# A change to a kernel

A Trainium2 kernel in raw Bass. Each change is traced through the code before it is run; then its result is given, and at the end why.

## The inputs

From the reference program:

~~~python
D_MODEL = 1024
BATCH = 1
SEQ = 1024
DEPTH = 1
DEC_BATCH = 1
DEC_SEQ = 2048
PAST_LEN = 128
N_META = 16
GRID_W = 64
Q_BLOCK = 128
ROPE_THETA = 10000.0
NORM_EPS = 1e-6
GQA_HEADS = 8
GQA_KV_HEADS = 2
GQA_HEAD_DIM = 64
GQA_WIDTH = GQA_HEADS * GQA_HEAD_DIM
MLA_HEADS = 8
MLA_Q_RANK = 256
MLA_KV_RANK = 128
MLA_NOPE_DIM = 64
MLA_ROPE_DIM = 32
MLA_V_DIM = 64
MLA_QK_DIM = MLA_NOPE_DIM + MLA_ROPE_DIM
MLA_WIDTH = MLA_HEADS * MLA_V_DIM
D_MIX = GQA_WIDTH + MLA_WIDTH
IN_SPLITS = (GQA_HEADS * GQA_HEAD_DIM,
             GQA_KV_HEADS * GQA_HEAD_DIM,
             GQA_KV_HEADS * GQA_HEAD_DIM,
             MLA_Q_RANK,
             MLA_KV_RANK,
             MLA_ROPE_DIM)
D_IN = 512 + 128 + 128 + 256 + 128 + 32
IN_SPLIT_POINTS = (512, 640, 768, 1024, 1152)
N_GROUPS = 4
EXPERTS_PER_GROUP = 8
N_EXPERTS = N_GROUPS * EXPERTS_PER_GROUP
TOP_K = 2
D_EXPERT = 256
MOE_BLOCK = 128
kernel_name = "hymba_gqa_mla_hier_moe_encoder"
~~~

The reference program's inputs, by name, type and shape:

~~~text
x_prompt: float32 [1, 1024, 1024]
x_sample: float32 [1, 2048, 1024]
meta_tokens: float32 [16, 1024]
norm_mix_g: float32 [1, 1024]
w_in: float32 [1, 1024, 1184]
gqa_q_norm_g: float32 [1, 64]
gqa_k_norm_g: float32 [1, 64]
mla_q_norm_g: float32 [1, 256]
mla_kv_norm_g: float32 [1, 128]
w_mla_q_up: float32 [1, 256, 768]
w_mla_kv_up: float32 [1, 128, 1024]
gqa_out_norm_g: float32 [1, 512]
mla_out_norm_g: float32 [1, 512]
w_out: float32 [1, 1024, 1024]
norm_ffn_g: float32 [1, 1024]
w_router_group: float32 [1, 1024, 4]
b_router_group: float32 [1, 4]
w_router_expert: float32 [1, 1024, 32]
b_router_expert: float32 [1, 32]
w_expert_gate: float32 [1, 32, 1024, 256]
w_expert_up: float32 [1, 32, 1024, 256]
w_expert_down: float32 [1, 32, 256, 1024]
norm_final_g: float32 [1024]
~~~

## The kernel

This version passes the check below. Parts that the changes do not touch are left out, as marked.

~~~python
import numpy as np
import concourse.bass as bass
from concourse import mybir
from contextlib import ExitStack
F32 = mybir.dt.float32
F32R = mybir.dt.float32r
I32 = mybir.dt.int32
U32 = mybir.dt.uint32
ALU = mybir.AluOpType
ACT = mybir.ActivationFunctionType
AX = mybir.AxisListType
P = 128
D = 1024
KC = D // P
SEQ, DEC_SEQ, META = 1024, 2048, 16
TOK = SEQ + DEC_SEQ
KEYS = TOK + META
TILES = TOK // P
SUP = 4
W = SUP * P
EPS = 1e-6
GH, GKV, GD = 8, 2, 64
MH, QR, KVR, ND, RD, VD = 8, 256, 128, 64, 32, 64
QKD = ND + RD
D_IN = 1184
ZG = 3
ZW = 396
D_PAD = ZG * ZW
ZQ, ZK, ZV, ZCQ, ZCKV, ZKR = 0, 512, 640, 768, 1024, 1152
GSCALE = GD ** -0.5
# ... lines 31 to 38 stand in the diff
BLOCKS_SURE = 2 * TOK // P
assert (2 * TOK + E * (P - 1)) // P < BLOCKS
def stage_project(nc, t):
    BT = 2
    BW = BT * P
    ROUNDS = TILES // (2 * BT)
    TR = 1056
    with ExitStack() as ctx:
        def sb(name, shape, dt=F32):
            return ctx.enter_context(nc.sbuf_tensor("a_" + name, shape, dt))
        def ps(name, shape):
            return ctx.enter_context(nc.psum_tensor("a_" + name, shape, F32))
        def sem(name):
            return ctx.enter_context(nc.semaphore("a_" + name))
        w_hi = sb("w_hi", [P, KC, D_PAD], F32R)
        w_lo = sb("w_lo", [P, KC, D_PAD], F32R)
# ... lines 55 to 57 left out
        ident = sb("ident", [P, P])
# ... lines 59 to 80 left out
        tA = sb("tA", [P, 4, GD])
# ... lines 82 to 89 stand in the diff
        vst_m = sb("vst_m", [P, BT, MH, VC])
        SIZES = [("qk_hi", 2 * 5 * BW), ("qk_lo", 2 * 5 * BW), ("mk_hi", 4 * BW), ("mk_lo", 4 * BW),
# ... lines 92 to 94 left out
        at = {}
# ... lines 96 to 100 left out
        mk_hi, mk_lo, qn_hi, qn_lo = [at[n].rearrange("p (a n) -> p a n", a=4) for n in ("mk_hi", "mk_lo", "qn_hi", "qn_lo")]
        qr_hi, qr_lo = [at[n].rearrange("p (a n) -> p a n", a=2) for n in ("qr_hi", "qr_lo")]
        trin = at["trin"].rearrange("p (s n) -> p s n", s=2)
        w_raw = stage[:, 0:KC * D_PAD].rearrange("p (c n) -> p c n", c=KC)
        psX = ps("psX", [P, 2, 512])
# ... lines 106 to 125 left out
        stored_m = sem("stored_m")
# ... lines 127 to 133 stand in the diff
            if B is None:
# ... lines 135 to 141 stand in the diff
            return [(1, 1), (0, 0), (0, 1), (1, 0)][k]
# ... lines 143 to 154 left out
        def _(sp):
# ... lines 156 to 159 left out
            def load_tab(T, s):
# ... lines 161 to 167 stand in the diff
                    p = slice(2 * kv * GD, 2 * kv * GD + 2 * GD)
                    out += [(t["KGH"][p, kc].rearrange("(d r) n -> r d n", d=2),
# ... lines 170 to 209 stand in the diff
                sp.wait_ge(tr_done, U + 1)
                sp.sem_inc(carrier, 1)
                sp.wait_ge(v_copied, U + 1)
                sp.sem_inc(carrier, 1)
# ... lines 214 to 280 left out
        def wait_stored_m(engine, B):
            if B is not None:
                engine.wait_ge(stored_m, 16 * META_M + 16 * STORES_M * B)
        @block.gpsimd
        def _(pool):
# ... lines 286 to 300 stand in the diff
                    T = 4 * g + 1 + k
# ... lines 302 to 309 left out
        def _(act):
# ... lines 311 to 345 left out
            def mla_out(B):
                units = FIRST if B is None else FULL
                wait_stored_m(act, B)
                for u, (kind, j) in enumerate(units):
# ... lines 350 to 354 left out
                    pair = slice(2 * j, 2 * j + 2)
                    if kind == "n":
                        nc.scalar.activation(qn_hi[:, pair, :].bitcast(F32R), two, ACT.Copy, scale=MSCALE).then_inc(mla_a, 1)
                    elif kind == "k" and B is None:
                        nc.scalar.activation(mk_hi[:, pair, P:P + META].bitcast(F32R), two[:, :, 0:META], ACT.Copy).then_inc(mla_a, 1)
                    elif kind == "k":
# ... lines 361 to 367 stand in the diff
            x_stats(0, 0)
# ... lines 369 to 398 left out
        def _(dve):
# ... lines 400 to 459 left out
            def mla_out(B):
# ... lines 461 to 465 left out
                for u, (kind, j) in enumerate(units):
# ... lines 467 to 469 left out
                    dve.wait_ge(mla_psum, past(B, "vknrs") + u + 1)
                    if kind in BY_ACT:
# ... lines 472 to 483 stand in the diff
                    elif kind == "n":
                        i = nc.vector.scalar_tensor_tensor(qn_lo[:, pair, :].bitcast(F32R), two, MSCALE, qn_hi[:, pair, :],
# ... lines 486 to 491 left out
            def mla_rope_out():
# ... lines 493 to 497 left out
                nc.vector.tensor_tensor(qr_lo[:, :, :].bitcast(F32R), qr_lo[:, :, :], qr_hi[:, :, :],
# ... lines 499 to 504 stand in the diff
            dve.wait_ge(setup, 16 * 6)
# ... lines 506 to 606 left out
def stage_attend(nc, t, mix, mix_loaded):
    with ExitStack() as ctx:
        def sb(name, shape, dt=F32):
            return ctx.enter_context(nc.sbuf_tensor("b_" + name, shape, dt))
        def ps(name, shape):
# ... lines 612 to 645 stand in the diff
        acc = ps("acc", [P, W])
        psO = ps("psO", [P, 2, W])
        psT = ps("psT", [P, 512])
# ... lines 649 to 651 left out
        ld_s = [sem("sample_loaded0"), sem("sample_loaded1")]
        ld_p = [sem("prompt_loaded0"), sem("prompt_loaded1")]
        s_psum = sem("s_psum")
# ... lines 655 to 660 stand in the diff
        ot_ready = sem("ot_ready")
# ... lines 662 to 665 left out
        m_psum = sem("m_psum")
        m_free = sem("m_free")
        nmx_ready = sem("nmx_ready")
        row_made = sem("row_made")
        row_loaded = sem("row_loaded")
        pool_carrier = sem("pool_carrier")
# ... lines 672 to 678 stand in the diff
                for c, (kc, kn, vc) in enumerate(ch):
                    ITEMS.append((qc, kc, kn, vc, c == 0, c == len(ch) - 1))
                BLOCKS_END.append((len(ITEMS) - 1, qc))
        NI = len(ITEMS)
        NB = len(BLOCKS_END)
# ... lines 684 to 694 stand in the diff
        UNIT_AT = {}
        calm = [j for j in range(R, R + SPAN) if j - 7 not in END_OF and ITEMS[j - DEN_LAG][2] != META]
# ... lines 697 to 721 stand in the diff
        def o_store(engine, h, b):
            engine.wait_ge(o_ready, h * NB + b + 3)
            if engine is not nc.scalar:
                engine.sem_inc(carrier, 1)
            qc = BLOCKS_END[b][1]
            engine.dma_start(t["O"].rearrange("(j p) c -> p j c", p=P)[:, qc // P:qc // P + SUP, bass.ds(h * VD, VD)],
                             ost[:, b % 2, :, :]).then_inc(o_stored[b % 2], 16)
        def over_heads(engine, head):
            def pair(i, lasts):
# ... lines 731 to 742 stand in the diff
                if part == "s":
                    q, k, sm = slice(SEQ, TOK), slice(SAMPLE, KT), ld_s[s]
                else:
                    q, k, sm = slice(0, SEQ), slice(0, SAMPLE), ld_p[s]
                def dma(dst, src):
                    sp.dma_start(dst.bitcast(F32), src).then_inc(sm, 16)
                if gqa:
# ... lines 750 to 756 left out
                    vh = i
                else:
# ... lines 759 to 764 left out
                    dma(k0[s][0:ND, k], t["KMH"][rk, k])
                    dma(k0[s][ND:QKD + 1, k], t["KRH"][:, k])
# ... lines 767 to 779 stand in the diff
                sp.dma_start(dst.bitcast(F32).rearrange("o (a b) -> o a b", b=P), nmxT[:, :].bitcast(F32)).then_inc(row_loaded, 16)
                sp.wait_ge(row_loaded, 16 * n + 16)
                sp.sem_inc(carrier, 1)
            sp.dma_start(ident[:, :], t["ident"]).then_inc(ident_loaded, 16)
            sp.wait_ge(cleared, 1)
            for s in range(2):
                load(s, 0, s, True, "s")
# ... lines 787 to 793 stand in the diff
                    return
                more = not isinstance(h, int) or h + 2 < HEADS
                kind = gqa if not isinstance(h, int) else h + 2 < GH
# ... lines 797 to 800 left out
                if more:
                    sp.wait_ge(pv_done, h * NI + NI + NP)
                    sp.sem_inc(carrier, 1)
                    load(h + 2, i + 1, s, kind, "p")
                o_store(sp, h, NB - 1)
            over_heads(sp, head)
# ... lines 807 to 840 stand in the diff
                for name in ("U2", "H2"):
                    act.dma_start(t[name][0:P, c * 256:c * 256 + 256], zeros[:, :]).then_inc(cleared_rows, 16)
# ... lines 843 to 848 stand in the diff
                        o_store(act, h, END_OF[j - 9])
                if not last:
# ... lines 851 to 857 left out
            for b in range(2):
                act.wait_ge(o_stored[b], 16 * (HEADS * NB // 2 + 1))
            act.wait_ge(cleared_rows, 2 * 16 * (D // 256))
# ... lines 861 to 880 stand in the diff
                dve.wait_ge(den_done, (h - GH) * NI + j + NP)
# ... lines 882 to 888 stand in the diff
# ... lines 889 to 892 left out
# ... lines 893 to 907 stand in the diff
                    dve.wait_ge(row_loaded, 16 * n)
                nc.vector.tensor_copy(nmxT[:, :], psT[0:TILES, 0:P])
# ... lines 910 to 931 left out
            nc.vector.tensor_tensor(pair_id[:, :], ident[:, 0:VD], ident[:, VD:2 * VD], ALU.add)
            nc.vector.memset(p_hi[:, :, :].bitcast(F32), 0.0)
# ... lines 934 to 944 stand in the diff
            finish(0)
            row(0, 0)
            dve.sem_inc(den_done, NP)
# ... lines 948 to 969 left out
        def _(pe):
            def qk(h, s, gqa, j):
                qc, kc, kn, _, _, _ = ITEMS[j]
# ... lines 973 to 980 left out
            def pv_hi(h, s, gqa, j):
                _, _, kn, vc, first, _ = ITEMS[j]
                b = BLOCK_OF[j]
# ... lines 984 to 992 stand in the diff
                else:
                    nc.tensor.matmul(psO[:, b % 2, :], v[s][:, vc, BOTH], p, start=first, stop=False)
            def pv_lo(h, s, gqa, j):
# ... lines 996 to 1004 stand in the diff
# ... lines 1005 to 1007 left out
                    i.then_inc(pv_done, 1)
                    return
# ... lines 1010 to 1023 stand in the diff
                nc.tensor.transpose(psT[0:TILES, 0:P], nmx[:, :], ident[:, :]).then_inc(t_psum, 1)
            def o_turn(h, b, u, gqa):
                pe.wait_ge(ot_ready, h * NB + b + 3)
                pe.wait_ge(t_free, u + 1)
                if not gqa:
                    pe.wait_ge(den_done, (h - GH) * NI + BLOCKS_END[b][0] + 1 + NP)
                for c in range(SUP):
                    cc = slice(c * P, c * P + P)
                    if gqa:
# ... lines 1033 to 1039 stand in the diff
            pe.sem_inc(o_ready, 2)
            pe.sem_inc(m_free, MB)
            pe.sem_inc(ot_ready, 2)
            pe.sem_inc(t_free, 1)
# ... lines 1044 to 1052 stand in the diff
                qk(0, 0, True, j)
# ... lines 1054 to 1056 left out
                    pv_lo(0, 0, True, j - LO_LAG)
# ... lines 1058 to 1064 stand in the diff
                i1 = i + s
                for j in range(R, NI):
                    qk(h, s, gqa, j)
# ... lines 1068 to 1073 stand in the diff
                    for u in units[1:]:
                        unit_of(h, i1, s, nxt, u)
# ... lines 1076 to 1080 left out
                for j in range(R):
# ... lines 1082 to 1089 left out
                    elif not last:
                        pv_lo(h + 1, 1 - s, nxt, j - LO_LAG)
# ... lines 1092 to 1098 stand in the diff
            return ctx.enter_context(nc.sbuf_tensor("c_" + name, shape, dt))
        def ps(name, shape):
            return ctx.enter_context(nc.psum_tensor("c_" + name, shape, F32))
        def sem(name):
# ... lines 1103 to 1111 stand in the diff
        b_r = sb("b_r", [NR, 1])
# ... lines 1113 to 1132 left out
        psY = ps("psY", [P, 2, 512])
# ... lines 1134 to 1140 stand in the diff
        x_loaded = [sem("x_loaded0"), sem("x_loaded1")]
        ostd_ready, orr_ready, os_ready = sem("ostd_ready"), sem("orr_ready"), sem("os_ready")
        oT_psum, oT_ready, hi_ready, lo_ready = sem("oT_psum"), sem("oT_ready"), sem("hi_ready"), sem("lo_ready")
# ... lines 1144 to 1164 left out
        def _(sp):
            def load_o(T, s):
                sp.dma_start(o[:, s, :], t["O"][bass.ds(T * P, P), :]).then_inc(o_loaded[s], 16)
            def load_x(T, s):
# ... lines 1169 to 1175 stand in the diff
            sp.dma_start(g_ffn[:, :], t["g_ffn"]).then_inc(small_loaded, 16)
# ... lines 1177 to 1197 left out
        def _(act):
# ... lines 1199 to 1217 left out
            def h_stats(T, s):
# ... lines 1219 to 1221 left out
                act.drain()
# ... lines 1223 to 1231 stand in the diff
            act.wait_ge(eps_ready, 1)
# ... lines 1233 to 1247 left out
        def _(dve):
# ... lines 1249 to 1281 left out
            def l_out(T):
                dve.wait_ge(l_psum, T + 1)
# ... lines 1284 to 1290 stand in the diff
            dve.drain()
            dve.wait_ge(mix_loaded, 16 * len(MIX_PARTS))
# ... lines 1293 to 1398 left out
        def sb(name, shape, dt=F32):
            return ctx.enter_context(nc.sbuf_tensor("r_" + name, shape, dt))
        def sem(name):
            return ctx.enter_context(nc.semaphore("r_" + name))
# ... lines 1403 to 1407 left out
        ones = sb("ones", [P, P])
        tok = sb("tok", [P, N])
        cols = sb("cols", [P, P])
# ... lines 1411 to 1432 left out
        both = sb("both", [P, N * E])
        total = sb("total", [P, N * E])
        before = sb("before", [P, N + 1, E])
# ... lines 1436 to 1439 left out
        base = sb("base", [P, N * E])
# ... lines 1441 to 1458 left out
        psT = ctx.enter_context(nc.psum_tensor("r_psT", [P, 2, 512], F32))
# ... lines 1460 to 1626 left out
        def sb(name, shape, dt=F32):
            return ctx.enter_context(nc.sbuf_tensor("e_" + name, shape, dt))
        def ps(name, shape):
            return ctx.enter_context(nc.psum_tensor("e_" + name, shape, F32))
        def sem(name):
            return ctx.enter_context(nc.semaphore("e_" + name))
        HC = DE // P
        HK = KC // 2
        ident = sb("ident", [P, P])
# ... lines 1636 to 1648 left out
        psX = ps("psX", [P, 2, 512])
# ... lines 1650 to 1665 left out
        carrier, pool_carrier = sem("carrier"), sem("pool_carrier")
# ... lines 1667 to 1871 left out
def stage_combine(nc, t):
    with ExitStack() as ctx:
        def sb(name, shape, dt=F32):
            return ctx.enter_context(nc.sbuf_tensor("f_" + name, shape, dt))
        def sem(name):
            return ctx.enter_context(nc.semaphore("f_" + name))
# ... lines 1878 to 1948 left out
def layouts(i):
# ... lines 1950 to 1952 left out
    rows = lambda a: np.broadcast_to(a, (P,) + a.shape)
    meta = np.zeros((P, D), f)
# ... lines 1955 to 1967 left out
        return np.repeat(co, 2, axis=1), np.stack([-si, si], axis=2).reshape(len(pr), rot)
# ... lines 1969 to 1972 left out
    cm, sm = angles(pr, pc, RD)
    rope_rows = np.concatenate([cg, sg, cm, sm], axis=1)
    rope_cols = np.stack([np.tile(a.T * f(MSCALE), (P // RD, 1))[:, P:] for a in (cm, sm)])
# ... lines 1976 to 1982 stand in the diff
        "w_vup": kv[:, :, ND:].reshape(KVR, MH * VD),
# ... lines 1984 to 1997 left out
SCRATCH = {
# ... lines 1999 to 2009 stand in the diff
# ... lines 2010 to 2019 left out
~~~

## The check

Each version is built for the chip and then run in the instruction-level simulator with its race detector on. The run must end, and the outputs must be finite and agree with the reference within bounds. A version can fail by a data race, a semaphore race, a deadlock, NaN or inf, wrong values, a read of memory that it has not written, or a refusal by the build. The simulator fills memory that was never written with NaN and refuses most reads of bytes that still belong to an earlier tile.

## Change 1, to the kernel above

~~~diff
--- before.py
+++ after.py
@@ -31,8 +31,7 @@
 MSCALE = QKD ** -0.5
 PAIRS = GH // 2
 NV = PAIRS + MH
-VC = 2 * VD
-KCOLS = KEYS + META
+VC = VD + 1
 G, EPG, E = 4, 8, 32
 DE = 256
 BLOCKS = 80
@@ -82,8 +81,8 @@
         qn = sb("qn", [P, 640])
         qs = sb("qs", [P, 640])
         kr_tmp = sb("kr_tmp", [P, 2 * RD])
-        kr = sb("kr", [P, 2, BW], F32R)
-        kr_hi, kr_lo = kr[0:RD + 1], kr[64:64 + RD]
+        kr_hi = sb("kr_hi", [RD + 1, 2, BW], F32R)
+        kr_lo = sb("kr_lo", [RD, 2, BW], F32R)
         cqT = sb("cqT", [P, 2, BW])
         ckvT = sb("ckvT", [P, BW])
         vst_g = sb("vst_g", [P, 2, BT, PAIRS, VC])
@@ -127,7 +126,7 @@
         carrier, pool_carrier = sem("carrier"), sem("pool_carrier")
         FULL = [("v", 0), ("v", 1), ("k", 0), ("k", 1), ("n", 0), ("n", 1), ("r", 0), ("s", 0)]
         FIRST = [("v", 1), ("k", 0), ("k", 1)]
-        BY_ACT, BY_DVE = "vkn", "vknrs"
+        BY_ACT, BY_DVE = "vkn", "knrs"
         def count(units, kinds):
             return sum(kind in kinds for kind, _ in units)
         def past(B, kinds):
@@ -135,7 +134,7 @@
                 return 0
             return count(FIRST, kinds) + B * count(FULL, kinds)
         STORES_T, STORES_M = 9, 7
-        META_T, META_M = 13, 5
+        META_T, META_M = 7, 3
         LAST = TILES
         block = ctx.enter_context(nc.Block())
         def place(k):
@@ -161,7 +160,11 @@
                 sp.dma_start(tab[:, s, :], t["rope_rows"][bass.ds(T * P, P), :]).then_inc(tab_loaded[s], 16)
             def load_cols(B):
                 sp.dma_start(colc[:, :, :], t["rope_cols"].rearrange("k p n -> p k n")[:, :, bass.ds(B * BW, BW)]).then_inc(col_loaded, 16)
-            def keys_t(b, c, n, kc):
+            def store_t(B, b):
+                meta = B is None
+                c = slice(P, P + META) if meta else slice(0, BW)
+                n = META if meta else BW
+                kc = bass.ds(0, META) if meta else bass.ds(B * BW + META, BW)
                 out = []
                 for kv in range(GKV):
                     r = slice(GD * kv, GD * kv + GD)
@@ -170,40 +173,35 @@
                              qk_hi[r, b, 4, c].unsqueeze(1).broadcast_to([GD, 2, n])),
                             (t["KGL"][2 * kv:2 * kv + 2, 0:GD, kc].rearrange("d r n -> r d n"),
                              qk_lo[r, b, 4, c].unsqueeze(1).broadcast_to([GD, 2, n]))]
-                return out + [(t["KRH"][:, kc], kr_hi[:, b, c].bitcast(F32)), (t["KRL"][:, kc], kr_lo[:, b, c].bitcast(F32))]
-            def keys_m(c, kc):
-                return [(t[name].rearrange("(j p) n -> p j n", p=P)[:, :, kc], tile[:, :, c])
-                        for name, tile in (("KMH", mk_hi), ("KML", mk_lo))]
-            def store_t(B, b):
+                out += [(t["KRH"][:, kc], kr_hi[:, b, c].bitcast(F32)), (t["KRL"][:, kc], kr_lo[:, b, c].bitcast(F32))]
                 g = slice(0, PAIRS * VC)
-                if B is None:
-                    c = slice(P, P + META)
-                    out = keys_t(b, c, META, bass.ds(0, META)) + keys_t(b, c, META, bass.ds(META + TOK, META))
-                    out += [(t["V"][bass.ds(0, META), g], vst_g[0:META, b, 1, :, :].rearrange("p h c -> p (h c)"))]
+                if meta:
+                    out += [(t["V"][kc, g], vst_g[0:META, b, 1, :, :].rearrange("p h c -> p (h c)"))]
                 else:
-                    kc, qc = bass.ds(B * BW + META, BW), bass.ds(B * BW, BW)
-                    out = keys_t(b, slice(0, BW), BW, kc)
+                    qc = bass.ds(B * BW, BW)
                     out += [(t["QGH"].rearrange("(j p) n -> p j n", p=P)[:, :, qc], qk_hi[:, b, 0:4, :]),
                             (t["QGL"].rearrange("(j p) n -> p j n", p=P)[:, :, qc], qk_lo[:, b, 0:4, :]),
                             (t["V"][kc, g].rearrange("(j p) c -> p j c", p=P),
                              vst_g[:, b, :, :, :].rearrange("p j h c -> p j (h c)"))]
-                assert len(out) == (META_T if B is None else STORES_T)
+                assert len(out) == (META_T if meta else STORES_T)
                 for o, i in out:
                     sp.dma_start(o, i).then_inc(stored_t[b], 16)
             def store_m(B):
+                meta = B is None
+                c = slice(P, P + META) if meta else slice(0, BW)
+                kc = bass.ds(0, META) if meta else bass.ds(B * BW + META, BW)
+                out = [(t[name].rearrange("(j p) n -> p j n", p=P)[:, :, kc], tile[:, :, c])
+                       for name, tile in (("KMH", mk_hi), ("KML", mk_lo))]
                 g = slice(PAIRS * VC, NV * VC)
-                if B is None:
-                    c = slice(P, P + META)
-                    out = keys_m(c, bass.ds(0, META)) + keys_m(c, bass.ds(META + TOK, META))
-                    out += [(t["V"][bass.ds(0, META), g], vst_m[0:META, 1, :, :].rearrange("p h c -> p (h c)"))]
+                if meta:
+                    out += [(t["V"][kc, g], vst_m[0:META, 1, :, :].rearrange("p h c -> p (h c)"))]
                 else:
-                    kc, qc = bass.ds(B * BW + META, BW), bass.ds(B * BW, BW)
-                    out = keys_m(slice(0, BW), kc)
+                    qc = bass.ds(B * BW, BW)
                     out += [(t[name].rearrange("(j p) n -> p j n", p=P)[:, :, qc], tile[:, :, :])
                             for name, tile in (("QNH", qn_hi), ("QNL", qn_lo), ("QRH", qr_hi), ("QRL", qr_lo))]
                     out += [(t["V"][kc, g].rearrange("(j p) c -> p j c", p=P),
                              vst_m[:, :, :, :].rearrange("p j h c -> p j (h c)"))]
-                assert len(out) == (META_M if B is None else STORES_M)
+                assert len(out) == (META_M if meta else STORES_M)
                 for o, i in out:
                     sp.dma_start(o, i).then_inc(stored_m, 16)
             def batch_t(U, B, b):
@@ -286,15 +284,13 @@
             def v_copy(T, s, b, j):
                 pool.wait_ge(z_ready, 3 * T + 2)
                 pool.sem_inc(pool_carrier, 1)
-                src = z[:, s, ZV:ZCQ].rearrange("p (h c) -> p h c", c=VD)
                 for copy in range(2):
-                    nc.gpsimd.tensor_copy(vst_g[:, b, j, copy:PAIRS:2, VD:VC].bitcast(F32R), src)
-                pool.drain()
-                for copy in range(2):
-                    i = nc.gpsimd.tensor_tensor(vst_g[:, b, j, copy:PAIRS:2, 0:VD].bitcast(F32R), src,
-                                                vst_g[:, b, j, copy:PAIRS:2, VD:VC], ALU.subtract)
+                    i = nc.gpsimd.tensor_copy(vst_g[:, b, j, copy:PAIRS:2, 0:VD],
+                                              z[:, s, ZV:ZCQ].rearrange("p (h c) -> p h c", c=VD))
                 i.then_inc(v_copied, 1)
             pool.sem_inc(stored_t[0], 16)
+            nc.gpsimd.memset(vst_g[:, :, :, :, :], 1.0)
+            pool.drain()
             v_copy(0, 0, 1, 1)
             def body(g, first, last):
                 for k in range(4):
@@ -361,7 +357,7 @@
                         nc.scalar.activation(mk_hi[:, pair, :].bitcast(F32R), two, ACT.Copy).then_inc(mla_a, 1)
                     else:
                         r = META if B is None else P
-                        nc.scalar.activation(vst_m[0:r, j, :, VD:VC].bitcast(F32R),
+                        nc.scalar.activation(vst_m[0:r, j, :, 0:VD],
                                              bank[0:r, :].rearrange("p (h c) -> p h c", c=VD), ACT.Copy).then_inc(mla_a, 1)
             act.wait_ge(consts, 1)
             xt_round(0, 0)
@@ -472,12 +468,7 @@
                         dve.wait_ge(mla_a, acts)
                     two = psX[:, u % 2, :].rearrange("p (a n) -> p a n", a=2)
                     pair = slice(2 * j, 2 * j + 2)
-                    if kind == "v":
-                        r = META if B is None else P
-                        i = nc.vector.tensor_tensor(vst_m[0:r, j, :, 0:VD].bitcast(F32R),
-                                                    psX[0:r, u % 2, :].rearrange("p (h c) -> p h c", c=VD),
-                                                    vst_m[0:r, j, :, VD:VC], ALU.subtract)
-                    elif kind == "k":
+                    if kind == "k":
                         c = slice(P, P + META) if B is None else slice(0, BW)
                         src = two[:, :, 0:META] if B is None else two
                         i = nc.vector.tensor_tensor(mk_lo[:, pair, c].bitcast(F32R), src, mk_hi[:, pair, c], ALU.subtract)
@@ -499,6 +490,7 @@
                                         ALU.subtract).then_inc(mla_rope, 1)
             nc.vector.memset(eps[:, :], EPS).then_inc(consts, 1)
             nc.vector.memset(kr_hi[RD:RD + 1, :, :].bitcast(F32), 1.0)
+            nc.vector.memset(vst_m[:, :, :, :], 1.0)
             dve.drain()
             xt_lo(0, 0)
             x_rstd(0, 0)
@@ -612,34 +604,34 @@
             return ctx.enter_context(nc.psum_tensor("b_" + name, shape, F32))
         def sem(name):
             return ctx.enter_context(nc.semaphore("b_" + name))
-        PROMPT, SAMPLE, META_S = META, META + SEQ, META + TOK
-        KT = KCOLS
+        PROMPT, SAMPLE = META, META + SEQ
+        KT = KEYS
         q0 = [sb(f"q0_{s}", [P, TOK], F32R) for s in range(2)]
         q1 = [sb(f"q1_{s}", [P, TOK], F32R) for s in range(2)]
         k0 = [sb(f"k0_{s}", [P, KT], F32R) for s in range(2)]
         k1 = [sb(f"k1_{s}", [P, KT], F32R) for s in range(2)]
-        v = [sb(f"v_{s}", [P, TILES, VC + 1], F32R) for s in range(2)]
-        v_meta = [sb(f"v_meta_{s}", [P, VC + 1], F32R) for s in range(2)]
-        REST, ROUNDED, BOTH = slice(0, VD), slice(VD, VC + 1), slice(0, VC)
+        v = [sb(f"v_{s}", [P, TILES, 2 * VD + 1], F32R) for s in range(2)]
+        v_raw = sb("v_raw", [P, TILES + 1, VD])
+        v_meta = [sb(f"v_meta_{s}", [P, 2 * VD + 1], F32R) for s in range(2)]
+        REST, HIGH, ROUNDED, BOTH = slice(0, VD), slice(VD, 2 * VD), slice(VD, 2 * VD + 1), slice(0, 2 * VD)
         M_HI, M_LO = slice(0, META), slice(32, 32 + META)
         ident = sb("ident", [P, P])
         pair_id = sb("pair_id", [P, VD])
         ones = sb("ones", [P, 1])
         zeros = sb("zeros", [P, 256])
-        NP = 6
+        NP = 5
         MB = 2
         prob = sb("prob", [P, NP, W])
         p_hi = sb("p_hi", [P, NP, W], F32R)
         p_lo = sb("p_lo", [P, NP, W], F32R)
         oT = sb("oT", [P, 2, W])
-        accS = sb("accS", [P, 2, W])
+        accS = sb("accS", [P, W])
         rden = sb("rden", [P, SUP])
         ost = sb("ost", [P, 2, SUP, VD])
-        CUT_S, CUT_P = [414, 414, 412, 412, 412], [348, 346, 346]
-        assert sum(CUT_S) == META + DEC_SEQ and sum(CUT_P) == META + SEQ
-        mx_s = sb("mx_s", [P, DEC_SEQ // P, len(CUT_S)])
-        mx_p = sb("mx_p", [P, SEQ // P, len(CUT_P)])
+        mx_s = sb("mx_s", [P, DEC_SEQ // P, 4])
+        mx_p = sb("mx_p", [P, SEQ // P, 2])
         nmx = sb("nmx", [P, TILES])
+        nmx_m = sb("nmx_m", [P, TILES])
         nmxT = sb("nmxT", [TILES, P], F32R)
         psS = ps("psS", [P, 2, W])
         psM = ps("psM", [P, MB, 512])
@@ -655,6 +647,7 @@
         p_ready = sem("p_ready")
         lo_ready = sem("lo_ready")
         lo_ready_dve = sem("lo_ready_dve")
+        v_rounded, v_ready = sem("v_rounded"), sem("v_ready")
         den_done = sem("den_done")
         meta_lo_ready = sem("meta_lo_ready")
         pv_done = sem("pv_done")
@@ -672,7 +665,7 @@
         carrier = sem("carrier")
         ITEMS = []
         BLOCKS_END = []
-        for base, n, k_at, meta_at in ((SEQ, DEC_SEQ, SAMPLE, META_S), (0, SEQ, PROMPT, 0)):
+        for base, n, k_at, meta_at in ((SEQ, DEC_SEQ, SAMPLE, 0), (0, SEQ, PROMPT, 0)):
             for qc in range(base, base + n, W):
                 ch = [(k_at + c * P, P, (base + c * P) // P) for c in range(n // P)]
                 ch.insert(1, (meta_at, META, TILES))
@@ -684,11 +677,10 @@
         END_OF = {j: b for b, (j, _) in enumerate(BLOCKS_END)}
         SAMPLE_LAST = BLOCKS_END[DEC_SEQ // W - 1][0]
         BLOCK_OF = [sum(e < j for e, _ in BLOCKS_END) for j in range(NI)]
-        UNITS = []
-        for first, tiles, at, cuts in ((SEQ // P, DEC_SEQ // P, SAMPLE, CUT_S), (0, SEQ // P, 0, CUT_P)):
-            for i in range(tiles):
-                UNITS += [(first + i, at + sum(cuts[:u]), cuts[u], u) for u in range(len(cuts))]
+        UNITS = [(SEQ // P + i, SAMPLE + u * 512, u) for i in range(DEC_SEQ // P) for u in range(4)]
+        UNITS += [(i, PROMPT + u * 512, u) for i in range(SEQ // P) for u in range(2)]
         NU = len(UNITS)
+        NM = NU + 1
         R = 6
         HI_LAG, LO_LAG, SPLIT_LAG, DEN_LAG = 2, 4, 2, 3
         SPAN = 70
@@ -697,25 +689,35 @@
         for u in range(NU):
             UNIT_AT.setdefault(calm[u * len(calm) // NU], []).append(u)
         FINISH_AT, ROW_AT = R + SPAN, R + SPAN + 3
+        POOL_EVERY = 8
+        V_AT = {16: slice(8, 16), 22: slice(16, 24), 40: slice(0, 8)}
         META_ITEM = [kn == META for _, _, kn, _, _, _ in ITEMS]
         NKEY = META_ITEM.count(False)
+        ON_POOL = [j for j in range(24, NI - 3) if j % POOL_EVERY == 0 and not META_ITEM[j]]
+        POOL_GQA, DVE_GQA = len(ON_POOL), NKEY - len(ON_POOL)
+        def on_pool(gqa, j):
+            return not gqa or j in ON_POOL
         def rest_of(h, j, gqa):
             n = META_ITEM[:j].count(False) + 1
-            return (lo_ready_dve, h * NKEY + n) if gqa else (lo_ready, (h - GH) * NKEY + n)
+            if not gqa:
+                return lo_ready, GH * POOL_GQA + (h - GH) * NKEY + n
+            before = sum(k < j for k in ON_POOL)
+            if j in ON_POOL:
+                return lo_ready, h * POOL_GQA + before + 1
+            return lo_ready_dve, h * DVE_GQA + n - before
         NUSE = NB + 1
         ROW_USE = sum(j + 6 < ROW_AT for j, _ in BLOCKS_END)
         assert all(j + 7 != ROW_AT for j, _ in BLOCKS_END)
         HEADS = GH + MH
         def loads_seen(i, gqa, part):
-            per_gqa, per_mla = (7, 9) if part == "s" else (9, 11)
+            per_gqa, per_mla = (7, 9) if part == "s" else (8, 10)
             if gqa:
                 return 16 * per_gqa * (i + 1)
             return 16 * per_mla * (i + 1) - 16 * (per_mla - per_gqa) * (GH // 2)
-        def slot_of(s, j):
-            return (s * NI + j) % NP
-        def reuse(s, j):
-            back = 2 * NI % NP
-            return back if s == 0 and j < back else NP
+        def slot_of(h, j):
+            return (h * NI + j) % NP
+        def bank_of(n, u):
+            return (n * NM + u) % MB
         def use(h, b, last):
             return h * NUSE + 1 + b + (1 if b >= ROW_USE and not last else 0)
         block = ctx.enter_context(nc.Block())
@@ -731,12 +733,11 @@
                 for s in range(2):
                     gqa, nxt, last = lasts[s]
                     head(2 * i + s, i, s, gqa, nxt, last)
-            with engine.Fori(0, GH // 2 - 1) as i:
-                pair(i, [(True, True, False)] * 2)
-            pair(GH // 2 - 1, [(True, True, False), (True, False, False)])
-            with engine.Fori(GH // 2, HEADS // 2 - 1) as i:
-                pair(i, [(False, False, False)] * 2)
-            pair(HEADS // 2 - 1, [(False, False, False), (False, None, True)])
+            for i in range(HEADS // 2):
+                lasts = []
+                for h in (2 * i, 2 * i + 1):
+                    lasts.append((h < GH, h + 1 < GH if h + 1 < HEADS else None, h + 1 == HEADS))
+                pair(i, lasts)
         @block.sync
         def _(sp):
             def load(h, i, s, gqa, part):
@@ -767,13 +768,17 @@
                     dma(k1[s][0:ND, k], t["KML"][rk, k])
                     dma(k1[s][ND:QKD, k], t["KRL"][:, k])
                     vh = m + PAIRS
-                vcol = bass.ds(vh * VC, VC)
+                vcol = bass.ds(vh * VC, VD)
+                if h > 0:
+                    sp.wait_ge(v_ready, 2 * h - (1 if part == "s" else 0))
+                    sp.sem_inc(carrier, 1)
                 if part == "s":
-                    dma(v[s][:, SEQ // P:TILES, BOTH], t["V"][META + SEQ:KEYS, vcol].rearrange("(c p) d -> p c d", p=P))
+                    sp.dma_start(v_raw[:, SEQ // P:TILES, :],
+                                 t["V"][META + SEQ:KEYS, vcol].rearrange("(c p) d -> p c d", p=P)).then_inc(sm, 16)
                 else:
-                    dma(v[s][:, 0:SEQ // P, BOTH], t["V"][META:META + SEQ, vcol].rearrange("(c p) d -> p c d", p=P))
-                    for rows in (M_HI, M_LO):
-                        dma(v_meta[s][rows, BOTH], t["V"][0:META, vcol])
+                    sp.dma_start(v_raw[:, 0:SEQ // P, :],
+                                 t["V"][META:META + SEQ, vcol].rearrange("(c p) d -> p c d", p=P)).then_inc(sm, 16)
+                    sp.dma_start(v_raw[0:META, TILES, :], t["V"][0:META, vcol]).then_inc(sm, 16)
             def row(n, s, gqa):
                 sp.wait_ge(row_made, n + 1)
                 dst = q1[s][GD:GD + 1, :] if gqa else q0[s][QKD:QKD + 1, :]
@@ -787,7 +792,9 @@
                 load(s, 0, s, True, "p")
             row(0, 0, True)
             for name in MIX_PARTS:
-                src = t["w_out"].rearrange("(p c) n -> p c n", c=KC)[:, 0:KC // 2, :] if name == "w_out" else t[name]
+                src = t[name]
+                if name == "w_out":
+                    src = src.rearrange("(p c) n -> p c n", c=KC)
                 sp.dma_start(mix[name], src).then_inc(mix_loaded, 16)
             def head(h, i, s, gqa, nxt, last):
                 if last:
@@ -807,34 +814,66 @@
         @block.gpsimd
         def _(pool):
             def remainder(h, s, gqa, j):
-                if gqa or META_ITEM[j]:
+                if META_ITEM[j] or not on_pool(gqa, j):
                     return
-                slot = slot_of(s, j)
+                slot = slot_of(h, j)
                 pool.wait_ge(p_ready, h * NI + j + 3)
                 nc.gpsimd.tensor_tensor(p_lo[:, slot, :], prob[:, slot, :], p_hi[:, slot, :].bitcast(F32),
                                         ALU.subtract).then_inc(lo_ready, 1)
+            def v_rest(n, c):
+                s = n % 2
+                if c.start == SEQ // P:
+                    pool.wait_ge(v_rounded, 3 * n + 1)
+                elif c.start > 0:
+                    pool.wait_ge(v_rounded, 3 * n + 2)
+                else:
+                    pool.wait_ge(v_rounded, 3 * n + 3)
+                m = nc.gpsimd.tensor_tensor(v[s][:, c, REST], v_raw[:, c, :], v[s][:, c, HIGH].bitcast(F32), ALU.subtract)
+                if c.start == 0:
+                    for rows in (M_HI, M_LO):
+                        m = nc.gpsimd.tensor_tensor(v_meta[s][rows, REST], v_raw[M_HI, TILES, :],
+                                                    v_meta[s][M_HI, HIGH].bitcast(F32), ALU.subtract)
+                    pool.drain()
+                if c.stop == TILES or c.start == 0:
+                    m.then_inc(v_ready, 1)
             pool.wait_ge(cleared, 1)
+            for c in V_AT.values():
+                v_rest(0, c)
             def head(h, i, s, gqa, nxt, last):
                 for j in range(NI):
                     remainder(h, s, gqa, j)
+                    if not last and j in V_AT:
+                        v_rest(h + 1, V_AT[j])
             over_heads(pool, head)
         @block.scalar
         def _(act):
             def exp(h, s, gqa, j):
                 _, _, kn, _, _, _ = ITEMS[j]
                 act.wait_ge(s_psum, h * NI + j + 1)
-                act.wait_ge(pv_done, h * NI + j + 1 + NP - reuse(s, j))
+                act.wait_ge(pv_done, h * NI + j + 1)
                 if not gqa:
-                    act.wait_ge(den_done, (h - GH) * NI + j + 1 + NP - reuse(s, j))
-                slot = slot_of(s, j)
+                    act.wait_ge(den_done, (h - GH) * NI + j + 1)
+                slot = slot_of(h, j)
                 nc.scalar.activation(p_hi[0:kn, slot, :], psS[0:kn, j % 2, :], ACT.Exp)
                 nc.scalar.activation(prob[0:kn, slot, :], psS[0:kn, j % 2, :], ACT.Exp).then_inc(p_ready, 1)
             def o_out(h, b, gqa):
                 r = VD + 1 if gqa else P
                 act.wait_ge(pv_done, h * NI + BLOCKS_END[b][0] + 1 + NP)
                 nc.scalar.activation(oT[0:r, b % 2, :], psO[0:r, b % 2, :], ACT.Copy).then_inc(ot_ready, 1)
+            def v_round(n, i, gqa, c):
+                s = n % 2
+                if c.start == SEQ // P:
+                    act.wait_ge(ld_s[s], loads_seen(i, gqa, "s"))
+                if c.start == 0:
+                    act.wait_ge(ld_p[s], loads_seen(i, gqa, "p"))
+                    for rows in (M_HI, M_LO):
+                        nc.scalar.activation(v_meta[s][rows, HIGH], v_raw[M_HI, TILES, :], ACT.Copy)
+                    act.drain()
+                nc.scalar.activation(v[s][:, c, HIGH], v_raw[:, c, :], ACT.Copy).then_inc(v_rounded, 1)
             act.sem_inc(pv_done, NP)
             act.wait_ge(cleared, 1)
+            for c in V_AT.values():
+                v_round(0, 0, True, c)
             for j in range(R):
                 exp(0, 0, True, j)
             for c in range(D // 256):
@@ -843,6 +882,8 @@
             def head(h, i, s, gqa, nxt, last):
                 for j in range(R, NI):
                     exp(h, s, gqa, j)
+                    if not last and j + 3 in V_AT:
+                        v_round(h + 1, i + s, nxt, V_AT[j + 3])
                     if j - 5 in END_OF:
                         o_out(h, END_OF[j - 5], gqa)
                     if j - 9 in END_OF:
@@ -861,20 +902,22 @@
         @block.vector
         def _(dve):
             def meta_rest(h, s, j):
-                slot = slot_of(s, j)
+                slot = slot_of(h, j)
                 nc.vector.tensor_tensor(p_hi[M_LO, slot, :], prob[M_HI, slot, :], p_hi[M_HI, slot, :].bitcast(F32),
                                         ALU.subtract).then_inc(meta_lo_ready, 1)
             def split(h, s, j):
+                if on_pool(True, j) and not META_ITEM[j]:
+                    return
                 dve.wait_ge(p_ready, h * NI + j + 3)
                 if META_ITEM[j]:
                     meta_rest(h, s, j)
                     return
-                slot = slot_of(s, j)
+                slot = slot_of(h, j)
                 nc.vector.tensor_tensor(p_lo[:, slot, :], prob[:, slot, :], p_hi[:, slot, :].bitcast(F32),
                                         ALU.subtract).then_inc(lo_ready_dve, 1)
             def den_add(h, s, j):
                 _, _, kn, _, first, last = ITEMS[j]
-                slot = slot_of(s, j)
+                slot = slot_of(h, j)
                 dve.wait_ge(p_ready, h * NI + j + 3)
                 if META_ITEM[j]:
                     meta_rest(h, s, j)
@@ -882,7 +925,7 @@
                 if first:
                     m = nc.vector.tensor_copy(acc[:, :], prob[:, slot, :])
                 else:
-                    out = accS[:, BLOCK_OF[j] % 2, :] if last else acc[0:kn, :]
+                    out = accS[:, :] if last else acc[0:kn, :]
                     m = nc.vector.tensor_tensor(out, acc[0:kn, :], prob[0:kn, slot, :], ALU.add)
                 m.then_inc(den_done, 1)
             def follow(h, s, gqa, j):
@@ -893,15 +936,19 @@
             def lag(gqa):
                 return SPLIT_LAG if gqa else DEN_LAG
             def unit(n, u):
-                q, _, n_keys, g = UNITS[u]
-                dve.wait_ge(m_psum, n * NU + u + 1)
+                q, _, g = UNITS[u]
+                dve.wait_ge(m_psum, n * NM + u + 1)
                 dst = mx_s[:, q - SEQ // P, g:g + 1] if q >= SEQ // P else mx_p[:, q, g:g + 1]
-                nc.vector.tensor_reduce(dst, psM[:, u % MB, 0:n_keys], AX.X, ALU.max).then_inc(m_free, 1)
+                nc.vector.tensor_reduce(dst, psM[:, bank_of(n, u), :], AX.X, ALU.max).then_inc(m_free, 1)
             def finish(n):
+                dve.wait_ge(m_psum, n * NM + NM)
+                nc.vector.tensor_reduce(nmx_m[:, :], psM[:, bank_of(n, NU), 0:TILES * META].rearrange("p (a b) -> p a b", b=META),
+                                        AX.X, ALU.max, negate=True).then_inc(m_free, 1)
                 dve.drain()
                 nc.vector.tensor_reduce(nmx[:, SEQ // P:], mx_s[:, :, :], AX.X, ALU.max, negate=True)
                 nc.vector.tensor_reduce(nmx[:, 0:SEQ // P], mx_p[:, :, :], AX.X, ALU.max, negate=True)
-                dve.drain().then_inc(nmx_ready, 1)
+                dve.drain()
+                nc.vector.tensor_tensor(nmx[:, :], nmx[:, :], nmx_m[:, :], ALU.min).then_inc(nmx_ready, 1)
             def row(n, u):
                 dve.wait_ge(t_psum, u + 1)
                 if not isinstance(n, int) or n > 0:
@@ -934,11 +981,11 @@
             nc.vector.memset(p_lo[:, :, :].bitcast(F32), 0.0)
             for s in range(2):
                 nc.vector.memset(v_meta[s][:, BOTH].bitcast(F32), 0.0)
-                nc.vector.memset(v_meta[s][:, VC:VC + 1].bitcast(F32), 0.0)
+                nc.vector.memset(v_meta[s][:, 2 * VD:2 * VD + 1].bitcast(F32), 0.0)
                 dve.drain()
                 for rows in (M_HI, M_LO):
-                    nc.vector.memset(v_meta[s][rows, VC:VC + 1].bitcast(F32), 1.0)
-                nc.vector.memset(v[s][:, :, VC:VC + 1].bitcast(F32), 1.0)
+                    nc.vector.memset(v_meta[s][rows, 2 * VD:2 * VD + 1].bitcast(F32), 1.0)
+                nc.vector.memset(v[s][:, :, 2 * VD:2 * VD + 1].bitcast(F32), 1.0)
             dve.drain().then_inc(cleared, 1)
             for u in range(NU):
                 unit(0, u)
@@ -984,9 +1031,11 @@
                 if kn == META:
                     return
                 pe.wait_ge(p_ready, h * NI + j + 3)
+                if j == 0:
+                    pe.wait_ge(v_ready, 2 * h + 1)
                 if first:
                     pe.wait_ge(ot_ready, h * NB + b + 1)
-                p = p_hi[:, slot_of(s, j), :]
+                p = p_hi[:, slot_of(h, j), :]
                 if gqa:
                     nc.tensor.matmul(psO[0:VD + 1, b % 2, :], v[s][:, vc, ROUNDED], p, start=first, stop=False)
                     nc.tensor.matmul(psO[0:VD, b % 2, :], v[s][:, vc, REST], p, start=False, stop=False)
@@ -996,9 +1045,11 @@
                 _, _, kn, vc, _, last = ITEMS[j]
                 b = BLOCK_OF[j]
                 if kn == META:
+                    if b == 0:
+                        pe.wait_ge(v_ready, 2 * h + 2)
                     pe.wait_ge(p_ready, h * NI + j + 3)
                     pe.wait_ge(meta_lo_ready, h * NB + b + 1)
-                    slot = slot_of(s, j)
+                    slot = slot_of(h, j)
                     if gqa:
                         nc.tensor.matmul(psO[0:VD, b % 2, :], v_meta[s][M_HI, REST], p_hi[M_HI, slot, :], start=False, stop=False)
                         i = nc.tensor.matmul(psO[0:VD + 1, b % 2, :], v_meta[s][0:48, ROUNDED], p_hi[0:48, slot, :],
@@ -1010,14 +1061,21 @@
                 ready, n = rest_of(h, j, gqa)
                 pe.wait_ge(ready, n)
                 r, cols = (VD + 1, ROUNDED) if gqa else (P, BOTH)
-                nc.tensor.matmul(psO[0:r, b % 2, :], v[s][:, vc, cols], p_lo[:, slot_of(s, j), :],
+                nc.tensor.matmul(psO[0:r, b % 2, :], v[s][:, vc, cols], p_lo[:, slot_of(h, j), :],
                                  start=False, stop=last).then_inc(pv_done, 1)
             def unit(n, s, gqa, u):
-                q, kc, kn, _ = UNITS[u]
-                pe.wait_ge(m_free, n * NU + u + 1)
+                q, kc, _ = UNITS[u]
+                pe.wait_ge(m_free, n * NM + u + 1)
                 r = P if gqa else QKD
-                nc.tensor.matmul(psM[:, u % MB, 0:kn], q0[s][0:r, q * P:q * P + P], k0[s][0:r, kc:kc + kn],
+                nc.tensor.matmul(psM[:, bank_of(n, u), :], q0[s][0:r, q * P:q * P + P], k0[s][0:r, kc:kc + 512],
                                  start=True, stop=True).then_inc(m_psum, 1)
+            def meta(n, s, gqa):
+                pe.wait_ge(m_free, n * NM + NM)
+                r = P if gqa else QKD
+                for q in range(TILES):
+                    m = nc.tensor.matmul(psM[:, bank_of(n, NU), q * META:q * META + META], q0[s][0:r, q * P:q * P + P],
+                                         k0[s][0:r, 0:META], start=True, stop=True)
+                m.then_inc(m_psum, 1)
             def row(n, u):
                 pe.wait_ge(nmx_ready, n + 1)
                 pe.wait_ge(t_free, u + 1)
@@ -1033,7 +1091,7 @@
                         m = nc.tensor.transpose(psT[:, c * (VD + 1):(c + 1) * (VD + 1)], oT[0:VD + 1, b % 2, cc], ident[0:VD + 1, 0:VD + 1])
                     else:
                         nc.tensor.matmul(psT[:, c * VD:c * VD + VD], oT[:, b % 2, cc], pair_id[:, :], start=True, stop=True)
-                        m = nc.tensor.matmul(psT[:, SUP * VD + c:SUP * VD + c + 1], accS[:, b % 2, cc], ones[:, :],
+                        m = nc.tensor.matmul(psT[:, SUP * VD + c:SUP * VD + c + 1], accS[:, cc], ones[:, :],
                                              start=True, stop=True)
                 m.then_inc(t_psum, 1)
             pe.sem_inc(p_ready, 2)
@@ -1044,9 +1102,10 @@
             pe.wait_ge(ident_loaded, 16)
             pe.wait_ge(ld_s[0], loads_seen(0, True, "s"))
             for u in range(NU):
-                if UNITS[u][0] == 0 and UNITS[u][3] == 0:
+                if UNITS[u][0] == 0 and UNITS[u][2] == 0:
                     pe.wait_ge(ld_p[0], loads_seen(0, True, "p"))
                 unit(0, 0, True, u)
+            meta(0, 0, True)
             row(0, 0)
             pe.wait_ge(row_loaded, 16)
             for j in range(R):
@@ -1058,7 +1117,7 @@
             def unit_of(h, i1, s, nxt, u):
                 if u == 0:
                     pe.wait_ge(ld_s[1 - s], loads_seen(i1, nxt, "s"))
-                if UNITS[u][0] == 0 and UNITS[u][3] == 0:
+                if UNITS[u][0] == 0 and UNITS[u][2] == 0:
                     pe.wait_ge(ld_p[1 - s], loads_seen(i1, nxt, "p"))
                 unit(h + 1, 1 - s, nxt, u)
             def head(h, i, s, gqa, nxt, last):
@@ -1068,6 +1127,8 @@
                     units = () if last else UNIT_AT.get(j, ())
                     for u in units[:1]:
                         unit_of(h, i1, s, nxt, u)
+                    if not last and j == FINISH_AT:
+                        meta(h + 1, 1 - s, nxt)
                     if not last and j == ROW_AT:
                         row(h + 1, h * NUSE + 1 + ROW_USE)
                     pv_hi(h, s, gqa, j - HI_LAG)
@@ -1092,7 +1153,7 @@
                 o_turn(h, NB - 1, use(h, NB - 1, last), gqa)
             over_heads(pe, head)
 MIX_PARTS = ("w_out", "g_out", "ident")
-MIX_SHAPES = ([P, KC // 2, D], [P, KC], [P, P])
+MIX_SHAPES = ([P, KC, D], [P, KC], [P, P])
 def stage_mix_out(nc, t, logits, mix, mix_loaded):
     with ExitStack() as ctx:
         def sb(name, shape, dt=F32):
@@ -1103,9 +1164,7 @@
             return ctx.enter_context(nc.semaphore("c_" + name))
         NR = G + E
         H = D // 2
-        w_first, g_out, ident = [mix[name] for name in MIX_PARTS]
-        w_second = sb("w_second", [P, KC // 2, D])
-        w_raw = [(w_first, w_second)[c // (KC // 2)][:, c % (KC // 2), :] for c in range(KC)]
+        w_raw, g_out, ident = [mix[name] for name in MIX_PARTS]
         w_hi = sb("w_hi", [P, KC, D], F32R)
         w_lo = sb("w_lo", [P, KC, D], F32R)
         w_r = sb("w_r", [P, KC, NR])
@@ -1134,7 +1193,7 @@
         psU = ps("psU", [P, 2, 512])
         psR = ps("psR", [NR, 512])
         psL = ps("psL", [P, 512])
-        small_loaded, second_loaded = sem("small_loaded"), sem("second_loaded")
+        small_loaded = sem("small_loaded")
         w_hi_ready, w_lo_ready = sem("w_hi_ready"), sem("w_lo_ready")
         eps_ready = sem("eps_ready")
         o_loaded = [sem("o_loaded0"), sem("o_loaded1")]
@@ -1169,7 +1228,6 @@
                 sp.dma_start(x[:, s, :], t["xall"][bass.ds(T * P + P, P), :]).then_inc(x_loaded[s], 16)
             load_o(0, 0)
             load_o(1, 1)
-            sp.dma_start(w_second[:, :, :], t["w_out"].rearrange("(p c) n -> p c n", c=KC)[:, KC // 2:KC, :]).then_inc(second_loaded, 16)
             load_x(0, 0)
             sp.dma_start(w_r[:, :, :], t["w_r"].rearrange("(p c) n -> p c n", c=KC)).then_inc(small_loaded, 16)
             sp.dma_start(b_r[:, :], t["b_r"]).then_inc(small_loaded, 16)
@@ -1223,9 +1281,7 @@
                 nc.scalar.activation(hstd[:, s:s + 1], hss[:, s:s + 1], ACT.Sqrt, scale=1.0 / D,
                                      bias=eps[:, 0:1]).then_inc(hstd_ready, 1)
             def w_round(c):
-                if c == KC // 2:
-                    act.wait_ge(second_loaded, 16)
-                nc.scalar.activation(w_hi[:, c, :], w_raw[c], ACT.Copy).then_inc(w_hi_ready, 1)
+                nc.scalar.activation(w_hi[:, c, :], w_raw[:, c, :], ACT.Copy).then_inc(w_hi_ready, 1)
             act.wait_ge(mix_loaded, 16 * len(MIX_PARTS))
             for c in range(2):
                 w_round(c)
@@ -1284,7 +1340,7 @@
                 nc.vector.tensor_copy(logits[:, bass.ds(T * NR, NR)], psL[:, 0:NR]).then_inc(l_ready, 1)
             def w_rest(c):
                 dve.wait_ge(w_hi_ready, c + 1)
-                nc.vector.tensor_tensor(w_lo[:, c, :], w_raw[c], w_hi[:, c, :].bitcast(F32),
+                nc.vector.tensor_tensor(w_lo[:, c, :], w_raw[:, c, :], w_hi[:, c, :].bitcast(F32),
                                         ALU.subtract).then_inc(w_lo_ready, 1)
             nc.vector.memset(lg[:, :], 0.0)
             nc.vector.memset(eps[:, :], EPS).then_inc(eps_ready, 1)
@@ -1976,7 +2032,7 @@
     inv_n = np.broadcast_to(np.array([1 / GD] * 10 + [1 / QR, 1 / KVR], f), (P, 12))
     a = {
         "xall": xall, "xallT": xall.reshape(TILES + 1, P, P, KC).transpose(0, 2, 3, 1).reshape(-1, D),
-        "ones": np.ones((PAIRS, KCOLS), f), "rope_rows": rope_rows, "rope_cols": rope_cols, "ident": np.eye(P, dtype=f),
+        "ones": np.ones((PAIRS, KEYS), f), "rope_rows": rope_rows, "rope_cols": rope_cols, "ident": np.eye(P, dtype=f),
         "g_mix": i["norm_mix_g"][0].reshape(P, KC), "g_cq": i["mla_q_norm_g"][0].reshape(2, P).T,
         "g_ckv": i["mla_kv_norm_g"][0].reshape(P, 1), "g_rows": g_rows, "inv_n": inv_n,
         "w_in": np.concatenate([i["w_in"][0], np.zeros((D, D_PAD - D_IN), f)], axis=1), "w_qup": qup, "w_kup": kv[:, :, :ND].reshape(KVR, MH * ND),
@@ -1999,11 +2055,11 @@
     "QGH": ([GH * GD, TOK], F32), "QGL": ([GH * GD, TOK], F32),
     "QNH": ([MH * ND, TOK], F32), "QNL": ([MH * ND, TOK], F32),
     "QRH": ([MH * RD, TOK], F32), "QRL": ([MH * RD, TOK], F32),
-    "KGH": ([PAIRS * GD, KCOLS], F32), "KGL": ([PAIRS, GD + 1, KCOLS], F32),
-    "KMH": ([MH * ND, KCOLS], F32), "KML": ([MH * ND, KCOLS], F32),
-    "KRH": ([RD + 1, KCOLS], F32), "KRL": ([RD, KCOLS], F32),
+    "KGH": ([PAIRS * GD, KEYS], F32), "KGL": ([PAIRS, GD + 1, KEYS], F32),
+    "KMH": ([MH * ND, KEYS], F32), "KML": ([MH * ND, KEYS], F32),
+    "KRH": ([RD + 1, KEYS], F32), "KRL": ([RD, KEYS], F32),
     "V": ([KEYS, NV * VC], F32),
-    "MX": ([TOK], F32), "O": ([TOK, D], F32),
+    "O": ([TOK, D], F32),
     "H2": ([P + TOK, D], F32), "U2": ([P + TOK, D], F32),
 }
 def kernel(**inputs):
~~~

### Trace

**1. Hunks in order.**
- `VC` becomes 65 and `KCOLS` goes.
- `kr_hi` and `kr_lo` become separate tiles.
- `BY_DVE = "knrs"`; `META_T, META_M = 7, 3`.
- `store_t` and `store_m` store the meta keys once.
- Pool `v_copy` is a plain copy, with a new memset of `vst_g`.
- ACT writes `vst_m[..., 0:VD]`; the DVE "v" branch goes; `vst_m` gets a memset.
- Attend buffers: `v_raw`, `nmx_m`, `NP = 5`, a single `accS`.
- New semaphores `v_rounded` and `v_ready`.
- Sample blocks read the meta keys at column 0.
- `UNITS` are 512 wide; `NM`, `bank_of`, `ON_POOL`, `rest_of`, `loads_seen`, `slot_of(h, j)`.
- The head loop is unrolled.
- SP loads `v_raw` and the whole `w_out`.
- New `v_rest`, `v_round`, `meta`, and a longer `finish`.
- `mix["w_out"]` doubles; `w_second`, `second_loaded` and `MX` go; scratch widths become `KEYS`.

**2. Project stores.** `store_t` has 2×2 key DMAs plus 2 `kr` DMAs. Meta adds 1, giving 7; a full batch adds 3, giving 9. `store_m` gives 2+1 = 3 and 2+4+1 = 7. All four asserts hold. Column 64 of `vst_g` comes from the memset, followed by `pool.drain()`.

**3. Removed DVE "v" branch.** With it go one increment per "v" unit and the DVE read of `psX`; `BY_DVE` drops "v" accordingly. The DVE wait on `mla_psum` uses `past(B, "vknrs")`, the count of all units, which is unchanged. ACT keeps `wait_stored_m(act, B)` before writing `vst_m`. The `vst_m` memset is followed by `dve.drain()`. Left out: lines 467 to 469, PE's `psX` waits, the wait linking that memset to ACT's first write, the `kr` writers and any use of `MX`.

**4. SBUF in attend, bytes per partition.**
- q 49,152; k 4×12,352 = 49,408; `v` 24,768; `v_raw` 6,400; `v_meta` 1,032.
- `ident`, `pair_id`, `ones`, `zeros` 1,796; `prob`, `p_hi`, `p_lo` 30,720.
- `oT`, `accS`, `rden`, `ost` 8,208; `mx`, `nmx`, `nmx_m`, `nmxT` 1,024; mix 33,312.

The sum is 205,820. If `logits` is 24×36 floats and live here, it is 209,276; its allocation is left out. The Trainium skill, "SBUF — State Buffer", gives about 208 KiB usable, so both sums are below it. Project gains 2,048 for `kr` and loses 8,064 in `vst`. Mix-out holds the same 32 KiB of raw weights as before.

**5. Geometry.** NI = 4×17 + 2×9 = 86. Block ends are 16, 33, 50, 67, 76, 85; meta items are 1, 18, 35, 52, 69, 78. `ON_POOL` is 24, 32, …, 80, which is 8 items; NKEY = 80 and `DVE_GQA` = 72. For j = 24: n = 24, before = 0, and the wait is `lo_ready` 8h+1. For j = 25: n = 25, before = 1; DVE has split items 0 to 25 less two meta and one Pool item, which is 23.

**6. Correction of step 5.** `META_ITEM[:25]` holds 23 key items, so n = 24 at j = 25 (23 at j = 24) and n − before = 23, matching DVE's count. MLA heads start at 8×8 = 64, the Pool total after GQA. The counts agree.

**7. `loads_seen`.** Part "s" keeps one V DMA, so 7 and 9 stand. Part "p" goes from three to two, so 9 and 11 become 8 and 10. `v_round(h+1, i+s, …)` passes pair index (h+1)//2.

**8. Can `v_raw` be overwritten early, or can the start hang?** Head 0 loads freely. ACT's three `v_round(0)` calls wait only on `cleared`, `ld_s[0]` and `ld_p[0]`. Pool waits `v_rounded` 1, 2, 3 and raises `v_ready` to 1, then 2. Head 1's loads wait for 1 and 2; neither depends on `row(0, 0, True)`. In head h, load (h+2, "s") waits 2h+3, raised at Pool j = 22; load (h+2, "p") waits 2h+4, raised at j = 40. ACT's rounds come at j = 13, 19, 37. Head 14 raises 31 and 32, which head 15 needs. ACT's reads of `v_raw` end before `v_rounded` rises.

**9. Do the `v_ready` increments cover earlier Pool instructions?** The 8:16 subtraction carries no increment, and in the 0:8 call the increment sits on the last 16-partition `v_meta` instruction, ahead of the drain. The Trainium skill, "GPSIMD Engine Reference", warns that consecutive Pool instructions are no barrier between cores. No Pool instruction here reads another's output. That page has completion needing all eight cores, idle ones included, each having finished its share of the previous instruction first. On that statement the earlier reads of `v_raw` are covered. For an output at partition 32 from inputs at 0, both inputs share a start partition; on the offset itself the Trainium skill does not say.

**10. `v` and `v_meta` against PE.** `pv_hi` at j = 0 waits `v_ready` 2h+1, and the first meta `pv_lo` waits 2h+2, before any prompt tile. ACT rewrites the prompt part only after `ld_p`, behind `sp.wait_ge(pv_done, h * NI + NI + NP)`. The sample part is also covered by `exp`'s wait on `pv_done` at j = 13, beyond the previous head. `act.drain()` puts the `v_meta` copies before `v_rounded`. Only rows 0:16 of `v_raw[:, TILES]` are read, and those are loaded.

**11. Slots with NP = 5.** `exp(j)` waits `pv_done ≥ h·86+j+1` with 5 preset, meaning `pv_lo(j−5)`, the last user of that slot: head 1, j = 0 takes slot 1, last used by item 81. With `LO_LAG` = 4, PE issues it in iteration j−1, so no cycle forms. The same wait orders Pool and DVE writers of `p_lo`.

**12. `psM`.** NU = 80 and NM = 81. `meta` waits `m_free ≥ 81n+81`; with 2 preset, unit 78 is reduced, and its bank equals `bank_of(n, 80)`. Unit 0 of n+1 follows unit 79 on the same bank, and unit 1 follows the `finish` reduce. Meta fills 384 columns with non-accumulating matmuls; units fill 512. `meta` at j = 76 follows the `ld_p` wait of unit 64, which also covers the sample blocks' meta keys. The minimum of negated maxima is the negated overall maximum, with a drain before it.

**13. Does single `accS` race?** The tightest gap is ends 76 and 85. The write at item 85 waits for `exp(85)`, hence `qk(85)`. The `o_turn` call site is left out; `ROW_USE = sum(j + 6 < ROW_AT for j, _ in BLOCKS_END)` points to iteration 82. The Trainium skill, "PSUM — Partial Sum Buffer", states that matmuls complete in program order, which closes it at that position.

**14. Forecast.** No printed line gives a certain fault. The riskiest new access is SP's overwrite of the shared `v_raw`, closed by `sp.wait_ge(v_ready, 2 * h - (1 if part == "s" else 0))`. Remaining risks, in the order met: a build refusal over space or the partition-32 Pool output, the unseen project waits, then Pool's uncounted instructions. The version is expected to pass.

Verdict before the run: it passes the check (chance of passing: 68 in 100).

### Result

The version failed with a data race.

~~~text
RaceCondition: Serialization hazard (Pool instruction with Q7 core 2 writing SBUF partitions 32-47 then Pool instruction with Q7 core 0 writing SBUF partitions 32-47): the earlier instruction is Pool instruction #59 and engine Pool is only synchronized with Pool instructions through #55 when the current instruction issues; two Q7 cores both reading, or both writing, the same 16 SBUF partitions at the same time can corrupt data and hang the Pool engine (seen on trn2 hardware). Make the Pool engine wait for the earlier instruction's completion before it issues the current one.
Earlier instruction:
I-3908 :  PL TensorTensor wait:S[b_v_rounded]>=3 out=[dt.float32r@b_v_0_set:[[3096, 128], [129, 8], [1, 64]]] in=[dt.float32@b_v_raw_set:[[1600, 128], [1, 512]], dt.float32@b_v_0_set+64:[[3096, 128], [129, 8], [1, 64]]] op=AluOpType.subtract 
Current instruction:
I-3910 :  PL TensorTensor out=[dt.float32r@b_v_meta_0_set+4128:[[129, 16], [1, 64]]] in=[dt.float32@b_v_raw_set+1536:[[1600, 16], [1, 64]], dt.float32@b_v_meta_0_set+64:[[129, 16], [1, 64]]] op=AluOpType.subtract  update:S[b_v_ready]++1
~~~

## Trying a fix

In `v_rest(0, slice(0, 8))` Pool instruction #59 (I-3908) subtracts into `v[s][:, c, REST]` over 128 partitions, so Q7 core 2 writes partitions 32-47. The loop over `(M_HI, M_LO)` then writes `v_meta`. Cores are counted from the operand's start partition, so for `M_LO` (I-3910, byte offset 4128 of `v_meta_0`) core 0 writes partitions 32-47. Pool is synchronized only through #55. Core 0 may finish its share of #59 and start I-3910 while core 2 is still writing. The change's `v_rest` sets this off: its `pool.drain()` stands only after the loop. A repair that keeps this `M_LO` write on Pool must finish the full-width Pool work ahead of it, including `remainder(40)` in later heads, before that write. A drain ahead of the loop serves every call; no other printed Pool instruction starts off partition 0.

~~~diff
--- before.py
+++ after.py
@@ -831,4 +831,5 @@
                 m = nc.gpsimd.tensor_tensor(v[s][:, c, REST], v_raw[:, c, :], v[s][:, c, HIGH].bitcast(F32), ALU.subtract)
                 if c.start == 0:
+                    pool.drain()
                     for rows in (M_HI, M_LO):
                         m = nc.gpsimd.tensor_tensor(v_meta[s][rows, REST], v_raw[M_HI, TILES, :],
~~~

The new drain completes every full-width Pool instruction before core 0 touches partitions 32-47, and the drain already after the loop separates that write from the next full-width one. Between the `M_HI` and `M_LO` instructions only core 0 works. No semaphore count, wait target or space total changes, and the drain waits on no other engine. The remaining risk is a fault this early message hid, in left-out waits or in the later heads. A pass is likely. Chance of passing: 77 in 100.

The patched version passed the check.

The pass confirms that a drain between the full-width subtractions and the `v_meta` writes removes the hazard, and no fault showed behind it; the patched version was not run on a chip. The patch cures the fault by a real ordering and gives up only the overlap of Pool's cores there, once per head. The cause's "byte offset 4128" is false: the message counts elements, 32×129.

## Why change 1 failed

The deciding rule comes from the message: two Q7 cores must not both read, or both write, the same 16 partitions at once, even in different tensors as here. The Trainium skill, "GPSIMD Engine Reference", confirms that consecutive Pool instructions are no barrier between cores. In the kernel before the change no printed Pool instruction started off partition 0: SP's DMAs filled both row ranges of `v_meta`, and the shift of `p_hi` from `M_HI` into `M_LO` in `meta_rest` ran on DVE, as it still does. The message reports corruption and hangs on trn2.

The trace in hindsight. Step 9 reached these lines and closed them wrongly. It cited the warning that Pool instructions are no barrier between cores, then set it aside with "No Pool instruction here reads another's output", as if read-after-write were the only hazard. It left the offset open without asking which core serves an instruction that reads `M_HI` and writes `M_LO`. Step 14 listed "the partition-32 Pool output" only as a possible build refusal, and its "No printed line gives a certain fault" is false: the printed lines of `v_rest` hold the fault. It also ranked SP's overwrite of `v_raw` as the riskiest new access, yet the patched version passed with that access unchanged. Step 5's slips, n = 24 at j = 24 and n = 25 at j = 25, are mended in step 6.

To carry over. When a change adds a Pool instruction with an operand that starts on other partitions than its other operands or than those of its Pool neighbours, work out which Q7 core touches which 16 partitions in it and in its Pool neighbours. Check that a drain or completion wait separates any two in which different cores both read, or both write, the same 16 partitions, even in different tensors, and any two in which one core reads what another core wrote.
